# A change to a kernel

A Trainium2 kernel in raw Bass for eight cores. Each change is traced through the code before it is run; then its result is given, and at the end why.

## The inputs

From the reference program:

~~~python
D_MODEL = 1024
BATCH = 8
SEQ = 2048
DEPTH = 1
DEC_BATCH = 128
DEC_SEQ = 1
PAST_LEN = 16384
PAGE_SIZE = 128
D_MIX = D_MODEL
HEAD_DIM = 64
D_A = D_MIX // 2
D_B = D_MIX - D_A
N_GROUPS_A = D_A // HEAD_DIM
N_GROUPS_B = D_B // HEAD_DIM
K_A = 31
K_B = 3
D_FF = 2816
D_IN = 2 * D_A + 3 * D_B
LN_EPS = 1e-5
ALPHA = (2 * DEPTH) ** 0.25
BETA = (8 * DEPTH) ** -0.25
kernel_name = "hybrid_conformer_shortconv_decoder_step"
def setup_inputs(seed: int = 0) -> dict:
    key = jax.random.key(seed)
    ks = iter(jax.random.split(key, 32))
    f32 = jnp.float32
    def nrm(shape, scale):
        return jax.random.normal(next(ks), shape, f32) * scale
    def gain(shape):
        return 1.0 + nrm(shape, 0.02)
    L = DEPTH
    return {
        "x_prompt": nrm((BATCH, SEQ, D_MODEL), 1.0),
        "x_sample": nrm((DEC_BATCH, DEC_SEQ, D_MODEL), 1.0),
        "state_conv_a": nrm((L, DEC_BATCH, K_A - 1, D_A), 0.5),
        "state_conv_b": nrm((L, DEC_BATCH, K_B - 1, D_B), 0.5),
        "ln_f1_g": gain((L, D_MODEL)),
        "ln_f1_b": nrm((L, D_MODEL), 0.02),
        "f1_wg": nrm((L, D_MODEL, D_FF), D_MODEL ** -0.5),
        "f1_wu": nrm((L, D_MODEL, D_FF), D_MODEL ** -0.5),
        "f1_wd": nrm((L, D_FF, D_MODEL), BETA * D_FF ** -0.5),
        "w_in": nrm((L, D_MODEL, D_IN), D_MODEL ** -0.5),
        "b_in": nrm((L, D_IN), 0.02),
        "w_dw_a": nrm((L, K_A, D_A), K_A ** -0.5),
        "b_dw_a": nrm((L, D_A), 0.02),
        "ln_conv_g": gain((L, D_A)),
        "ln_conv_b": nrm((L, D_A), 0.02),
        "w_dw_b": nrm((L, K_B, D_B), K_B ** -0.5),
        "w_o": nrm((L, D_MIX, D_MODEL), BETA * D_MIX ** -0.5),
        "b_o": nrm((L, D_MODEL), 0.02),
        "ln_mix_g": gain((L, D_MODEL)),
        "ln_mix_b": nrm((L, D_MODEL), 0.02),
        "f2_wg": nrm((L, D_MODEL, D_FF), D_MODEL ** -0.5),
        "f2_wu": nrm((L, D_MODEL, D_FF), D_MODEL ** -0.5),
        "f2_wd": nrm((L, D_FF, D_MODEL), BETA * D_FF ** -0.5),
        "ln_f2_g": gain((L, D_MODEL)),
        "ln_f2_b": nrm((L, D_MODEL), 0.02),
    }
~~~

## The kernel

This version passes the check below. Parts that the changes do not touch are left out, as marked.

~~~python
import contextlib
import numpy as np
import concourse.bass as bass
import concourse.mybir as mybir
from concourse.bass_utils import run_bass_kernel_spmd
F32 = mybir.dt.float32
BF16 = mybir.dt.bfloat16
AF = mybir.ActivationFunctionType
ALU = mybir.AluOpType
AX = mybir.AxisListType
D = 1024
FF = 2816
# ... lines 13 to 17 left out
SEQ = 2048
NS = 16
KA = 31
KB = 3
NCORE = 8
BLK = 1024
# ... lines 24 to 26 left out
NWIN = 4
NXR = 5
NT = 17
NTOK = SEQ + NS
UW = 544
C_BIN = 0
C_WA = C_BIN + NIC
C_BA = C_WA + 4 * KA
C_LG = C_BA + 4
# ... lines 36 to 43 stand in the diff
    ENGS = ("pe", "act", "dve", "pool", "sp")
    def __init__(self, nc, stack):
        self.nc = nc
        self.stack = stack
        self.ops = []
        self.lastw = {}
        self.readers = {}
        self.dma_cnt = {}
        self.sems = {}
        self.eng_ops = {e: [] for e in self.ENGS}
# ... lines 54 to 57 left out
    def op(self, eng, fn, reads=(), writes=(), dma=None):
        o = _Op()
        o.eng = eng
        o.fn = fn
        o.inc = False
        o.waits = []
        o.count = 0
        oid = len(self.ops)
        deps = {}
        for r in reads:
            w = self.lastw.get(r)
            if w is not None:
                deps[w] = True
        for wt in writes:
            w = self.lastw.get(wt)
            if w is not None and w not in deps:
                deps[w] = False
            for rd in self.readers.get(wt, ()):
                if rd not in deps:
                    deps[rd] = False
        deps.pop(oid, None)
        o.deps = deps
        if dma is not None:
            self.dma_cnt[dma] = self.dma_cnt.get(dma, 0) + 16
            o.dma = (dma, self.dma_cnt[dma])
            self.sem(dma)
        else:
            o.dma = None
        for r in reads:
            self.readers.setdefault(r, []).append(oid)
        for wt in writes:
            self.lastw[wt] = oid
            self.readers[wt] = []
        o.idx = len(self.eng_ops[eng])
        self.eng_ops[eng].append(o)
        self.ops.append(o)
        return oid
    def finalize(self, final_wait_eng="sp"):
# ... lines 96 to 100 left out
        for o in self.ops:
# ... lines 102 to 120 left out
            for s, v in dma_w.items():
                seen_dma[e][s] = v
                o.waits.append(("dma", s, v))
            for f, idx in eng_w.items():
# ... lines 125 to 127 left out
                o.waits.append(("eng", f, prod))
# ... lines 129 to 137 left out
        def body_for(ename):
            def body(eng):
                for o in self.eng_ops[ename]:
# ... lines 141 to 145 left out
                    ins = o.fn(eng)
                    if o.dma is not None:
                        ins.then_inc(sems[o.dma[0]], 16)
                    elif o.inc:
                        ins.then_inc(esem[ename], 1)
# ... lines 151 to 160 left out
def build_nc():
    nc = bass.Bass("TRN2", target_bir_lowering=False)
    dt = nc.dram_tensor
    def din(name, shape):
        return dt(name, list(shape), F32, kind="ExternalInput").ap()
# ... lines 166 to 172 left out
    sca = din("sca", [NS * 30, DA])
    scb = din("scb", [NS * 2, DA])
    scat = din("scat", [128, 4 * NS * 30])
    scbt = din("scbt", [128, 4 * NS * 2])
    wgu = [din("wgu1", [NFC, 128, 2 * KC * 128]), din("wgu2", [NFC, 128, 2 * KC * 128])]
    wdd = [din("wd1", [FF, D]), din("wd2", [FF, D])]
    win = din("win", [NIC, 128, KC * 128])
    wod = din("wo", [D, D])
    lnbc = din("lnbc", [6, 128, D])
# ... lines 182 to 188 stand in the diff
    ys = dout("ys", [NS, D])
    nap = dout("nap", [128, 4, 30])
    nbp = dout("nbp", [128, 4, 2])
    nas = dout("nas", [NS * 29, DA])
    nasl = dout("nasl", [128, 4, NS])
    nbs = dout("nbs", [NS, DA])
    nbsl = dout("nbsl", [128, 4, NS])
    sca3 = sca.rearrange("(s j) c -> s j c", j=30)
    nas3 = nas.rearrange("(s j) c -> s j c", j=29)
    scb3 = scb.rearrange("(s j) c -> s j c", j=2)
    stack = contextlib.ExitStack()
    with stack:
        def sb(name, shape, dtype):
            return stack.enter_context(nc.sbuf_tensor("sb_" + name, list(shape), dtype))
        P = Prog(nc, stack)
# ... lines 204 to 210 stand in the diff
        xA = sb("xA", [128, 4, KC, 256], BF16)
        xB = sb("xB", [128, KC, NTOK - BLK], BF16)
        ring = sb("ring", [128, NSLOT, 2 * KC * 128], BF16)
        wring = sb("wring", [128, NWIN, KC * 128], BF16)
        wo = sb("wo", [128, KC, D], BF16)
        xr = sb("xr", [128, NXR, D], F32)
        xb = sb("xb", [128, 2, D], BF16)
        sg = sb("sg", [128, 2, 512], F32)
        stt = sb("stt", [128, 4, 2, 6], F32)
        mv = sb("mv", [128, 4, 4], F32)
        sttc = sb("sttc", [128, 4, 6], F32)
        mvc = sb("mvc", [128, 4, 4], F32)
        hbg = sb("hbg", [128, 4], F32)
        haloU = sb("haloU", [128, 4, 30], BF16)
# ... lines 225 to 227 left out
        accS = sb("accS", [128, 4, NS], F32)
# ... lines 229 to 236 left out
        WDC = 1024
        class Carve:
            def __init__(self, lo, hi):
                self.o, self.hi = lo, hi
# ... lines 241 to 245 left out
            def bf(self, n):
                a = RW[:, 2 * self.o:2 * self.o + n]
                self.o += (n + 1) // 2
                assert self.o <= self.hi, (self.o, self.hi)
                return a
        c0 = Carve(0, 5 * WDC)
        sgm = c0.f32(2 * 512).rearrange("p (s t) -> p s t", s=2)
# ... lines 253 to 259 stand in the diff
        accBS = c0.f32(4 * NS).rearrange("p (c t) -> p c t", c=4)
        c1 = Carve(5 * WDC, 11 * WDC)
        accA = c1.f32(8 * 512).rearrange("p (s c t) -> p s c t", s=2, c=4)
        catB = c1.bf(8 * 512).rearrange("p (s c t) -> p s c t", s=2, c=4)
        xnc = wring[:, 0:2, :].bitcast(F32)
        catA = wring[:, 2:4, :].rearrange("p s (c t) -> p (s c) t", c=2)
        WR = [("wring", i) for i in range(NWIN)]
        sgx = dgb[:, 0, 0:512].bitcast(F32)
# ... lines 268 to 272 left out
        ps = stack.enter_context(nc.psum_tensor("ps", [128, 8 * 512], F32))
        psb = ps[:].bitcast(BF16)
        def pst(b, n=1):
            return [("ps", b + i) for i in range(n)]
        def bank(b, n=512):
            return ps[:, b * 512:b * 512 + n]
        class Rot:
            def __init__(self, items):
                self.items, self.i = list(items), 0
            def __call__(self):
                v = self.items[self.i % len(self.items)]
# ... lines 284 to 290 stand in the diff
            ub.items, ub.i = list(items), 0
        sgr = Rot(range(2))
        sgmr = Rot(range(2))
        xrr = Rot(range(NXR))
        xbr = Rot(range(2))
        mvr = Rot(range(4))
        mvcr = Rot(range(4))
        dgr = Rot(range(2))
        def cc(col):
# ... lines 300 to 305 stand in the diff
            if tok0 >= BLK:
                return xB[:, k, tok0 - BLK:tok0 - BLK + n]
            (p, o) = divmod(tok0, 256)
            if o + n <= 256:
                return xA[:, p, k, o:o + n]
            assert o == 0 and n == 512
            return xA[:, p:p + 2, k, :]
        def xall(tok0, n):
            if tok0 >= BLK:
# ... lines 315 to 321 left out
        def fetch_wgu(i, parts=1):
            if i < len(wgu_seq):
# ... lines 324 to 326 left out
                for q in range(parts):
                    P.op("pool", lambda e, q=q: e.dma_start(out=ring[:, s, q * m:(q + 1) * m],
                                                            in_=wgu[w][f][:, q * m:(q + 1) * m], max_dma_last_dim=8192),
                         writes=[("ring", s, 0), ("ring", s, 1)] if parts == 1 else [("ring", s, q)],
                         dma="ring%d_%d" % (s, q))
# ... lines 332 to 358 left out
        def load_xr(t, src, rtok=()):
            rtok = list(rtok) + list(gate[0])
            s = xrr()
            n = tok(t)[1]
            P.op("sp", lambda e: e.dma_start(out=xr[:n, s, :], in_=src), reads=list(rtok), writes=[("xr", s)],
                 dma="xr_ld%d" % s)
            return s
# ... lines 366 to 373 left out
        def xpose_from(t, src, rtoks, bk):
            (tok0, n) = tok(t)
            def pe(e):
                for k in range(KC):
                    ins = e.transpose(out=psb[:, bk * 1024 + k * n: bk * 1024 + (k + 1) * n],
                                      in_=src[:n, k * 128:(k + 1) * 128], identity=ident_bf[:n, :n])
                return ins
# ... lines 381 to 393 left out
        def ln_head(t, s, bk, in_scale, eps, s2=None):
# ... lines 395 to 470 left out
        def store_xr(t, s, dst, wtok=()):
            n = tok(t)[1]
            P.op("sp", lambda e: e.dma_start(out=dst, in_=xr[:n, s, :]), reads=[("xr", s)], writes=list(wtok),
                 dma="xr_st%d" % s)
        def spill(which, t):
            (tok0, n) = tok(t)
            return xsp[which][tok0:tok0 + n, :]
# ... lines 478 to 500 left out
        def up_items(which, b, hooks=None):
# ... lines 502 to 525 left out
        def down(which, b, in_scale, eps, final, npar=0, aux=None):
            tl = [b * 8 + i for i in range(8)]
# ... lines 528 to 530 left out
            src = (lambda t: (x_src(t), ())) if which == 0 else (lambda t: (spill(1, t), [("x2", t)]))
            slots = {}
            pairs = {}
# ... lines 534 to 541 left out
            def mms(i, lo, hi, h_outer=False):
                t = tl[i]
                (tok0, n) = tok(t)
                l0 = tok0 - b * BLK
                yb = pairs[i]
                def pe(e, hs):
                    for f in range(lo, hi):
                        for h in hs:
                            ins = e.matmul(ps[:n, (yb + h) * 512:(yb + h + 1) * 512], lhsT=hT[:, f, l0:l0 + n],
                                           rhs=wd[:, f, h * 512:(h + 1) * 512], start=(f == 0), stop=(f == NFC - 1))
                    return ins
                def peq(e):
                    for f in range(lo, hi):
                        for j in range(4):
                            ins = e.matmul(ps[32 * j:32 * j + NS, yb * 512:yb * 512 + 256], lhsT=hT[:, f, l0:l0 + NS],
                                           rhs=wd[:, f, 256 * j:256 * j + 256], start=(f == 0), stop=(f == NFC - 1),
                                           tile_position=(0, 32 * j))
# ... lines 559 to 563 left out
                elif h_outer:
                    for a, n2, bk in ((0, 512, yb), (512, 256, yb + 1), (768, 256, 2)):
                        def pec(e, a=a, n2=n2, bk=bk):
                            for f in range(lo, hi):
                                ins = e.matmul(bank(bk, n2)[:n], lhsT=hT[:, f, l0:l0 + n],
# ... lines 569 to 577 left out
            for i, t in enumerate(tl):
# ... lines 579 to 585 left out
                    for c in range(0, NFC, 2):
                        mms(i, c, c + 2)
                else:
                    mms(i, 0, NFC, h_outer=(final and b == 1 and i == len(tl) - 1))
                while len(pend) > (1 if late is None else 0) and not final:
                    xpose(*pend.pop(0), tb())
# ... lines 592 to 598 stand in the diff
                def fin_tail(i, ctx):
                    t = tl[i]
                    if not final:
                        c = ln_tail2(ctx)
                        store_xr(t, slots[i], spill(0, t), [("x1", t)])
# ... lines 604 to 611 stand in the diff
                    pre(i + nsk)
                    continue
                if i == len(tl) - 1:
                    ctx = ln_head(t, slots[i], pairs[i], in_scale, eps)
                    return pend, lambda: pend.append(fin_tail(i, ctx))
                pend.append(fin(i))
                if late is not None:
                    pend.append(fin(*late))
                    late = None
                pre(i + nsk)
        def block_C(b):
            MC = ["RMC"]
            out = []
# ... lines 625 to 634 stand in the diff
            def proj(slot, tok0, n, bk):
                def pe(e):
                    for k in range(KC):
                        ins = e.matmul(bank(bk, n), lhsT=wring[:, slot, k * 128:(k + 1) * 128],
                                       rhs=xcol(k, tok0, n), start=(k == 0), stop=(k == KC - 1))
                    return ins
                P.op("pe", pe, reads=[("wring", slot)] + xtoks(tok0, n), writes=pst(bk))
            def tB(ch, p, sl):
                s1, s2 = sl
                P.op("dve", lambda e: e.tensor_copy(out=V[:, 0:2], in_=haloV[:, ch, :]),
                     reads=[("haloV", ch)] + MC, writes=["Vh"])
                for (tok0, n, pieces) in gs(p):
                    b1, b2, q = cb5(), cb5(), sgmr()
# ... lines 648 to 652 left out
                    for (lo, m, o) in pieces:
                        dst, wt = (VSb[:, ch, :], [("VS", ch)]) if o is None else (V[:, 2 + o:2 + o + m], halves("V", o, m))
# ... lines 655 to 668 left out
                if has_s(p):
                    cb3 = CB[:, ch, :].rearrange("p (s j) -> p s j", j=2)
                    P.op("dve", lambda e: e.tensor_scalar(out=accBS[:, ch, :], in0=cb3[:, :, 0], scalar1=cc(wb), scalar2=None,
                                                          op0=ALU.mult), reads=["CB", "cst"] + MC, writes=[("accBS", ch)])
                    P.op("dve", lambda e: e.scalar_tensor_tensor(
                        out=accBS[:, ch, :], in0=cb3[:, :, 1], scalar=cc(wb + 1), in1=accBS[:, ch, :],
                        op0=ALU.mult, op1=ALU.add), reads=["CB", "cst", ("accBS", ch)] + MC, writes=[("accBS", ch)])
                    P.op("dve", lambda e: e.scalar_tensor_tensor(
                        out=accBS[:, ch, :], in0=VSb[:, ch, :], scalar=cc(wb + 2), in1=accBS[:, ch, :],
# ... lines 678 to 686 stand in the diff
                    proj(s2, tok0, n, b2)
                    P.op("act", lambda e, n=n, b1=b1, q=q: e.activation(
                        out=sgm[:, q, :n], in_=bank(b1, n), func=AF.Tanh, scale=0.5, bias=hbg[:, ch:ch + 1]),
                        reads=pst(b1) + ["hbg"] + MC, writes=[("sgm", q)])
                    P.op("dve", lambda e, n=n, q=q: e.tensor_scalar(out=sgm[:, q, :n], in0=sgm[:, q, :n], scalar1=0.5,
# ... lines 692 to 751 stand in the diff
                        out=accS[:, ch, :], in0=USb[:, ch, :], scalar=cc(wa + 30), in1=redS[:, ch, :],
                        op0=ALU.mult, op1=ALU.add), reads=[("US", ch), ("redS", ch), "cst"] + MC, writes=[("accS", ch)])
                    P.op("dve", lambda e: e.tensor_scalar(out=accS[:, ch, :], in0=accS[:, ch, :], scalar1=cc(C_BA + ch),
                                                          scalar2=None, op0=ALU.add),
                         reads=[("accS", ch), "cst"], writes=[("accS", ch)])
            sl = {}
            def get(key, *fos):
                sl[key] = [next_win(fo) for fo in fos]
# ... lines 760 to 762 left out
            for ch in range(4):
# ... lines 764 to 777 left out
                def g0(ch=ch):
                    get("G", 8 + ch)
                    tG(ch, 0, sl["G"][0])
                def b1(ch=ch):
                    tB(ch, 1, sl["B"])
                    fw(2)
                    rep_in(ch, 1)
                def g1(ch=ch):
                    tG(ch, 1, sl["G"][0])
                    fw(1)
                out += [a0, a1]
# ... lines 789 to 795 stand in the diff
            b, par = u // 2, u % 2
            tl = [u * 4 + i for i in range(4)] + ([16] if u == 3 else [])
            nt = len(tl)
# ... lines 799 to 821 stand in the diff
                                                      op0=ALU.add), reads=[("mvc", m)], writes=[("vec", m)])
                P.op("pool", lambda e: e.tensor_tensor(out=mvc[:n, m, 2:3], in0=mvc[:n, m, 3:4], in1=neghalf[:n, 0:1],
                                                       op=ALU.pow), reads=[("vec", m), "neghalf"], writes=[("rsc", m)])
# ... lines 825 to 838 stand in the diff
                def pe(e):
                    for ch in range(4):
                        ins = e.transpose(out=ps[:, bk * 512 + ch * n: bk * 512 + (ch + 1) * n],
                                          in_=xnc[:n, sl, ch * 128:(ch + 1) * 128], identity=ident[:n, :n])
                    return ins
                P.op("pe", pe, reads=[("xnc", sl), "ident"] + WR, writes=pst(bk))
                for ch in range(4):
                    dst = catA[:, ch, l0(t):l0(t) + n] if t < 16 else catS[:, ch, :]
                    wt = ("catA", ch, t % 4) if t < 16 else ("catS", ch)
# ... lines 848 to 851 left out
            def S3(t):
# ... lines 853 to 857 left out
                def peq(e):
                    for k in (4, 5, 6, 7, 0, 1, 2, 3):
                        for j in range(4):
                            ins = e.matmul(ps[32 * j:32 * j + NS, 4 * 512:4 * 512 + 256], lhsT=catS[:, k, :],
                                           rhs=wo[:, k, 256 * j:256 * j + 256], start=(k == 4), stop=(k == 3),
                                           tile_position=(0, 32 * j))
                    return ins
                def pe(e):
                    for k in (4, 5, 6, 7, 0, 1, 2, 3):
                        for h in range(2):
                            ins = e.matmul(ps[:n, (4 + h) * 512:(5 + h) * 512], lhsT=lhs(k),
                                           rhs=wo[:, k, h * 512:(h + 1) * 512], start=(k == 4), stop=(k == 3))
                    return ins
                rt = [("catS", k) for k in range(8)] if t == 16 else \
                    [("catA", k, t % 4) for k in range(4)] + [("catB", (par, k), h) for k in range(4) for h in range(2)]
# ... lines 873 to 884 stand in the diff
                    xbs[k] = cast_xb(tl[k], xslot[k])
# ... lines 886 to 892 stand in the diff
                        s2 = quarter_gather(4)
                        def late(k=k, s2=s2):
                            ctxs[k] = ln_head(tl[k], xslot[k], 4, ALPHA, EPS, s2)
                            finish(k)
                        left.append(late)
                        left.append(lambda k=k: xpose(tl[k], xbs[k], tb()))
                for k in at(i, 5, True):
                    xpose(tl[k], xbs[k], mb())
                for k in at(i, 4, True):
                    xbs[k] = cast_xb(tl[k], xslot[k])
                for k in at(i, 3, True):
                    finish(k)
                for k in at(i, 2, True):
                    ctxs[k] = ln_head(tl[k], xslot[k], 4, ALPHA, EPS)
# ... lines 907 to 913 stand in the diff
            P.op("pool", lambda e: e.dma_start(out=wo[:, 2 * q:2 * q + 2, :],
                                               in_=wod[256 * q:256 * q + 256, :].rearrange("(k p) d -> p k d", p=128)),
                 writes=[("wo", q)], dma="wo%d" % q)
        left = []
        def mixer(b, w, pend, lead, gC, gE):
# ... lines 919 to 927 left out
            if b == 1:
                def outs():
                    for src, dst, rt, key in ((haloV, nbp, "haloV", "st_nbp"), (VSb, nbsl, "VS", "st_nbs1"),
                                              (lastU, nap, "lastU", "st_nap"), (USb, nasl, "US", "st_nas1")):
                        P.op("sp", lambda e, src=src, dst=dst: e.dma_start(out=dst, in_=src[:, :, :]),
                             reads=[(rt, c) for c in range(4)] + ["RMC"], dma=key)
                side.append((outs, 0.0))
            e_a, e_b = unit_E(2 * b), unit_E(2 * b + 1)
            loads = [lambda i=i: load_wd(w, i) for i in range(11)]
# ... lines 937 to 944 stand in the diff
            else:
                side[-2] = (side[-2][0], 0.0)
            side.append((lambda: ([mode(k) for k in WR], mode("RMC"), banks(0, 1, 2)), 0.0))
            side.append((ea.pop(0)[1], gC))
            order = []
            while ea and ea[0][0] != "B5":
                order.append(("a",) + ea.pop(0))
# ... lines 952 to 984 left out
        def sample_state():
# ... lines 986 to 992 left out
            def chan(ch):
# ... lines 994 to 997 left out
                P.op("dve", lambda e: e.tensor_reduce(out=redS[:, ch, :], in_=prod.rearrange("p (s j) -> p s j", j=30),
                                                      axis=AX.X, op=ALU.add), reads=["prod"] + hrow(20), writes=[("redS", ch)])
            out.append(lambda: [chan(ch) for ch in range(4)])
            return out
        def fetch_xt(j):
            t0, n, src = (BLK + 512 * j, 512, xtb[j]) if j < 2 else (SEQ, NS, xts)
# ... lines 1004 to 1018 left out
        P.op("act", lambda e: e.activation(out=dummy[0:1, 4:5], in_=dummy[0:1, 5:6], func=AF.Silu), reads=["dummy_act"],
             writes=["dummy_act2"])
        P.op("dve", lambda e: e.memset(haloU[:], 0.0), writes=[("haloU", c) for c in range(4)])
        P.op("dve", lambda e: e.memset(haloV[:], 0.0), writes=[("haloV", c) for c in range(4)])
        P.op("dve", lambda e: e.memset(neghalf[:], -0.5), writes=["neghalf"])
        for m in RMS:
# ... lines 1025 to 1031 stand in the diff
        def consts2():
            P.op("dve", lambda e: e.tensor_copy(out=ident_bf[:], in_=ident[:]), reads=["ident"], writes=["ident_bf"])
            P.op("dve", lambda e: e.tensor_scalar(out=hbg[:, :], in0=cst[:, C_BIN + 4:C_BIN + 8], scalar1=0.5, scalar2=None,
                                                  op0=ALU.mult), reads=["cst"], writes=["hbg"])
            P.op("dve", lambda e: e.scalar_tensor_tensor(out=lnp[:, :], in0=lnp[:, :], scalar=1.0 / ALPHA, in1=lnb[:, 1, :],
                                                         op0=ALU.mult, op1=ALU.add),
                 reads=["lnp", ("lnb", 1)], writes=["lnp"])
        banks(0, 1, 2, 3, 4, 5, 6)
        def warm(n):
            def pe(e):
                for _ in range(n):
                    ins = e.matmul(bank(7), lhsT=dgb[:, 0, 0:128], rhs=dgb[:, 0, 128:640], start=True, stop=True)
                return ins
# ... lines 1045 to 1064 left out
        ev.sort(key=lambda v: v[0])
# ... lines 1066 to 1087 left out
def _prep_weights(inputs):
# ... lines 1089 to 1099 left out
    ln = [inputs[k][0] for k in ("ln_f1_g", "ln_f1_b", "ln_mix_g", "ln_mix_b", "ln_f2_g", "ln_f2_b")]
    out["lnbc"] = np.ascontiguousarray(np.broadcast_to(np.stack(ln).astype(f32)[:, None, :], (6, 128, D)))
    cst = np.zeros((128, NCST), f32)
    cst[:, C_BIN:C_BIN + NIC] = np.asarray(inputs["b_in"][0], f32).reshape(NIC, 128).T
    wa = np.asarray(inputs["w_dw_a"][0], f32)
    cst[:, C_WA:C_WA + 4 * KA] = wa.reshape(KA, 4, 128).transpose(2, 1, 0).reshape(128, 4 * KA)
    cst[:, C_BA:C_BA + 4] = np.asarray(inputs["b_dw_a"][0], f32).reshape(4, 128).T
    cst[:, C_LG:C_LG + 4] = np.asarray(inputs["ln_conv_g"][0], f32).reshape(4, 128).T
# ... lines 1108 to 1125 stand in the diff
def kernel(**inputs):
    f32 = np.float32
    if "nc" not in _NC_CACHE:
        _NC_CACHE["nc"] = build_nc()
    nc = _NC_CACHE["nc"]
    shared = _prep_weights(inputs)
    x_prompt = np.asarray(inputs["x_prompt"], f32)
    x_sample = np.asarray(inputs["x_sample"], f32)
# ... lines 1134 to 1164 left out
~~~

## The check

Each version is built for the chip and then run in the instruction-level simulator with its race detector on. The run must end, and the outputs must be finite and agree with the reference within bounds. A version can fail by a data race, a semaphore race, a deadlock, NaN or inf, wrong values, a read of memory that it has not written, or a refusal by the build. The simulator fills memory that was never written with NaN and refuses most reads of bytes that still belong to an earlier tile.

## Change 1, to the kernel above

~~~diff
--- before.py
+++ after.py
@@ -36,8 +36,9 @@
 C_LB = C_LG + 4
 C_WB = C_LB + 4
 C_WP = C_WB + 4 * KB
-NCST = C_WP + 128
-R2W = 540
+C_BP = C_WP + 256
+NCST = C_BP + 8
+R2W = 268
 class _Op:
     __slots__ = ("eng", "fn", "deps", "dma", "idx", "inc", "waits", "count")
 class Prog:
@@ -182,7 +183,7 @@
     cstd = din("cst", [128, NCST])
     bod = din("bo", [1, D])
     identd = din("ident", [128, 128])
-    estkd = din("estk", [128, 4, 32])
+    estkd = din("estk", [128, 16])
     uscr = nc.dram_tensor("uscr", [2, 128, UW], BF16).ap()
     xsp = [nc.dram_tensor("x1s", [NT * 128, D], F32).ap(), nc.dram_tensor("x2s", [NT * 128, D], F32).ap()]
     yp = dout("yp", [SEQ, D])
@@ -204,7 +205,7 @@
         ident = sb("ident", [128, 128], F32)
         ident_bf = sb("ident_bf", [128, 128], BF16)
         cst = sb("cst", [128, NCST], F32)
-        E4 = sb("E4", [128, 4, 32], F32)
+        E16 = sb("E16", [128, 16], F32)
         dgb = sb("dgb", [128, 1, 8 * 128], BF16)
         lnp = sb("lnp", [128, D], F32)
         lnb = sb("lnb", [128, 2, D], F32)
@@ -253,7 +254,7 @@
         V = c0.f32(514)
         accB = c0.f32(512)
         U = c0.bf(2 * UW).rearrange("p (s t) -> p s t", s=2)
-        R2 = c0.bf(8 * R2W).rearrange("p (s g t) -> p s g t", s=2, g=4)
+        R2 = c0.bf(16 * R2W).rearrange("p (s g t) -> p s g t", s=2, g=8)
         lastU = c0.f32(4 * 30).rearrange("p (c t) -> p c t", c=4)
         USb = c0.f32(4 * NS).rearrange("p (c t) -> p c t", c=4)
         VSb = c0.f32(4 * NS).rearrange("p (c t) -> p c t", c=4)
@@ -284,7 +285,18 @@
                 self.i += 1
                 return v
         ub = Rot((0, 1, 2, 3))
-        mb = Rot((3, 6, 7))
+        class Spare:
+            def __init__(self):
+                self.used, self.n = {3: 0, 6: 0, 7: 0}, 0
+            def mark(self, *bks):
+                self.n += 1
+                for k in bks:
+                    self.used[k] = self.n
+            def __call__(self):
+                k = min(self.used, key=lambda k: (self.used[k], k))
+                self.mark(k)
+                return k
+        mb = Spare()
         cb5 = Rot((4, 5, 6, 7))
         tb = Rot((0, 1))
         def banks(*items):
@@ -300,6 +312,13 @@
             return cst[:, col:col + 1]
         def tok(t):
             return (t * 128, 128) if t < 16 else (2048, NS)
+        def prow(ap, t):
+            if t == 16:
+                return ap[2048:2048 + NS, :]
+            j = t // 2
+            return ap[256 * j:256 * j + 256, :].rearrange("(r f) d -> f r d", f=2)[t % 2]
+        def two(ap):
+            return ap.rearrange("p (i f) -> p i f", f=2)
         def xtoks(tok0, n):
             return [("xT", t) for t in range(NT) if tok(t)[0] < tok0 + n and tok(t)[0] + tok(t)[1] > tok0]
         def xcol(k, tok0, n):
@@ -592,7 +611,7 @@
                 for h in aux.get(i, ()):
                     h()
                 if final and b == 1 and i == len(tl) - 1:
-                    ln_parts(slots[i], pairs[i], in_scale, eps, yp[t * 128:(t + 1) * 128, :])
+                    ln_parts(slots[i], pairs[i], in_scale, eps, prow(yp, t))
                     continue
                 def fin(i, s2=None):
                     return fin_tail(i, ln_head(tl[i], slots[i], pairs[i], in_scale, eps, s2))
@@ -604,8 +623,7 @@
                         return (t, c)
                     ln_tail(ctx)
                     if final:
-                        (tok0, n) = tok(t)
-                        store_xr(t, slots[i], yp[tok0:tok0 + n, :] if t < 16 else ys[:, :])
+                        store_xr(t, slots[i], prow(yp, t) if t < 16 else ys[:, :])
                         return None
                 if t == 16:
                     late = (i, quarter_gather(pairs[i]))
@@ -625,10 +643,10 @@
             def gs(p):
                 tok0 = (2 * b + p) * 512
                 if b == 1 and p == 1:
-                    return [(tok0, 264, ((0, 264, 0),)), (tok0 + 264, 264, ((0, 248, 264), (248, NS, None)))]
+                    return [(tok0, 256, ((0, 256, 0),)), (tok0 + 256, 272, ((0, 256, 256), (256, NS, None)))]
                 return [(tok0, 512, ((0, 512, 0),))]
             def halves(name, o, m, p=None):
-                return [(name, h) if p is None else (name, p, h) for h in range(2) if (o < 264 if h == 0 else o + m > 264)]
+                return [(name, h) if p is None else (name, p, h) for h in range(2) if (o < 256 if h == 0 else o + m > 256)]
             def ME(p):
                 return ["RM5", "RM6"][p]
             has_s = lambda p: b == 1 and p == 1
@@ -678,9 +696,10 @@
                         op0=ALU.mult, op1=ALU.add), reads=[("VS", ch), "cst", ("accBS", ch)] + MC, writes=[("accBS", ch)])
             def tA(ch, p, sl):
                 s1, s2 = sl
-                P.op("dve", lambda e: e.tensor_copy(out=U[:, p, 0:30], in_=haloU[:, ch, :]),
+                Ud = U[:, p, :].rearrange("c (f i) -> c i f", f=2)
+                P.op("dve", lambda e: e.tensor_copy(out=Ud[:, 0:15, :], in_=two(haloU[:, ch, :])),
                      reads=[("haloU", ch)] + MC, writes=[("Uh", p)])
-                P.op("dve", lambda e: e.memset(U[:, p, 542:UW], 0.0), reads=MC, writes=[("Uz", p)])
+                P.op("dve", lambda e: e.memset(Ud[:, 271:272, :], 0.0), reads=MC, writes=[("Uz", p)])
                 for (tok0, n, pieces) in gs(p):
                     b1, b2, q = cb5(), cb5(), sgmr()
                     proj(s1, tok0, n, b1)
@@ -692,60 +711,71 @@
                                                                     scalar2=0.5, op0=ALU.mult, op1=ALU.add),
                          reads=[("sgm", q)] + MC, writes=[("sgm", q)])
                     for (lo, m, o) in pieces:
-                        dst, wt = (USb[:, ch, :], [("US", ch)]) if o is None else (U[:, p, 30 + o:30 + o + m], halves("U", o, m, p))
+                        dst, wt = (two(USb[:, ch, :]), [("US", ch)]) if o is None else \
+                            (Ud[:, 15 + o // 2:15 + (o + m) // 2, :], halves("U", o, m, p))
                         P.op("dve", lambda e, lo=lo, m=m, b2=b2, q=q, dst=dst: e.scalar_tensor_tensor(
-                            out=dst, in0=ps[:, b2 * 512 + lo:b2 * 512 + lo + m], scalar=cc(C_BIN + ch),
-                            in1=sgm[:, q, lo:lo + m], op0=ALU.add, op1=ALU.mult),
+                            out=dst, in0=two(ps[:, b2 * 512 + lo:b2 * 512 + lo + m]), scalar=cc(C_BIN + ch),
+                            in1=two(sgm[:, q, lo:lo + m]), op0=ALU.add, op1=ALU.mult),
                             reads=pst(b2) + [("sgm", q), "cst"] + MC, writes=wt)
-                        if has_s(p) and o == 264:
+                        if has_s(p) and o == 256:
                             P.op("dve", lambda e, b2=b2, q=q: e.scalar_tensor_tensor(
-                                out=lastU[:, ch, :], in0=ps[:, b2 * 512 + 218:b2 * 512 + 248], scalar=cc(C_BIN + ch),
-                                in1=sgm[:, q, 218:248], op0=ALU.add, op1=ALU.mult),
+                                out=lastU[:, ch, :], in0=ps[:, b2 * 512 + 226:b2 * 512 + 256], scalar=cc(C_BIN + ch),
+                                in1=sgm[:, q, 226:256], op0=ALU.add, op1=ALU.mult),
                                 reads=pst(b2) + [("sgm", q), "cst"] + MC, writes=[("lastU", ch)])
-                P.op("dve", lambda e: e.tensor_copy(out=haloU[:, ch, :], in_=U[:, p, 512:542]),
+                P.op("dve", lambda e: e.tensor_copy(out=two(haloU[:, ch, :]), in_=Ud[:, 256:271, :]),
                      reads=[("U", p, 1)] + MC, writes=[("haloU", ch)])
                 P.op("sp", lambda e: e.dma_start(out=uscr[p], in_=U[:, p, :]),
                      reads=[("U", p, 0), ("U", p, 1), ("Uh", p), ("Uz", p)] + MC, writes=[("uscr", p)], dma="us_%d" % p)
             def rep_in(ch, p):
-                src = uscr[p].rearrange("(g c) t -> c g t", g=4)
-                for s_ in range(4):
-                    P.op("sp", lambda e, s_=s_: e.dma_start(out=R2[32 * s_:32 * s_ + 32, p, :, :], in_=src[:, :, s_:s_ + R2W]),
-                         reads=[("uscr", p)] + MC, writes=[("R2", p, s_)], dma="r2_%d_%d" % (p, s_))
+                src = uscr[p].rearrange("(g c) (f i) -> f c g i", g=8, f=2)
+                for o in range(8):
+                    P.op("sp", lambda e, o=o: e.dma_start(out=R2[16 * o:16 * o + 16, p, :, :],
+                                                          in_=src[o % 2][:, :, o // 2:o // 2 + R2W]),
+                         reads=[("uscr", p)] + MC, writes=[("R2", p, o)], dma="r2_%d_%d" % (p, o))
             def tG(ch, p, s1):
                 for (tok0, n, pieces) in gs(p):
                     bk = cb5()
                     proj(s1, tok0, n, bk)
                     for (lo, m, o) in pieces:
                         if o is not None:
-                            dst, wt = catB[:, p, ch, o:o + m], halves("catB", o, m, (p, ch))
-                            a, rt = accB[:, o:o + m], ["accB", "RM7"] + MC
+                            j = m // 256
+                            dst = catB[:, p, ch, o:o + m].rearrange("p (j f i) -> p j i f", j=j, f=2)
+                            wt = halves("catB", o, m, (p, ch))
+                            a, rt = accB[:, o:o + m].rearrange("p (j i f) -> p j i f", j=j, f=2), ["accB", "RM7"] + MC
+                            y = ps[:, bk * 512 + lo:bk * 512 + lo + m].rearrange("p (j i f) -> p j i f", j=j, f=2)
                         else:
                             dst, wt = catS[:, 4 + ch, :], [("catS", 4 + ch)]
                             a, rt = accBS[:, ch, :], [("accBS", ch)] + MC
-                        P.op("dve", lambda e, lo=lo, m=m, bk=bk, dst=dst, a=a: e.scalar_tensor_tensor(
-                            out=dst, in0=ps[:, bk * 512 + lo:bk * 512 + lo + m], scalar=cc(C_BIN + 8 + ch), in1=a,
+                            y = ps[:, bk * 512 + lo:bk * 512 + lo + m]
+                        P.op("dve", lambda e, dst=dst, a=a, y=y: e.scalar_tensor_tensor(
+                            out=dst, in0=y, scalar=cc(C_BIN + 8 + ch), in1=a,
                             op0=ALU.add, op1=ALU.mult),
                             reads=pst(bk) + ["cst"] + rt, writes=wt)
             def tD0(ch):
-                wcol = C_WP + ch * 32
+                wcol = C_WP + ch * 64
                 P.op("dve", lambda e: e.tensor_tensor(
-                    out=dgb[:, 0, :].rearrange("p (q g c) -> p q g c", q=8, g=4),
-                    in0=E4[:, :, :].unsqueeze(1).to_broadcast([128, 8, 4, 32]),
-                    in1=cst[:, wcol:wcol + 32].rearrange("p (q g) -> p q g", q=8).unsqueeze(3).to_broadcast([128, 8, 4, 32]),
-                    op=ALU.mult), reads=["E4", "cst"], writes=[("dgb", 0)])
+                    out=dgb[:, 0, :].rearrange("p (a c f) -> p a c f", a=32, f=2),
+                    in0=E16[:, :].unsqueeze(1).unsqueeze(3).to_broadcast([128, 32, 16, 2]),
+                    in1=cst[:, wcol:wcol + 64].rearrange("p (a f) -> p a f", a=32).unsqueeze(2).to_broadcast([128, 32, 16, 2]),
+                    op=ALU.mult), reads=["E16", "cst"], writes=[("dgb", 0)])
             def tD(ch, p):
                 bk = cb5()
                 def pe(e):
-                    for q in range(8):
-                        for g_ in range(4):
-                            ins = e.matmul(ps[32 * g_:32 * g_ + 32, bk * 512:(bk + 1) * 512],
-                                           lhsT=dgb[:, 0, q * 128 + 32 * g_: q * 128 + 32 * g_ + 32],
-                                           rhs=R2[:, p, g_, 4 * q: 4 * q + 512],
-                                           start=(q == 0), stop=(q == 7), tile_position=(0, 32 * g_))
+                    for hh in range(2):
+                        for q in range(4):
+                            for g_ in range(4):
+                                g = 4 * hh + g_
+                                ins = e.matmul(ps[32 * g_:32 * g_ + 32, bk * 512 + 256 * hh:bk * 512 + 256 * hh + 256],
+                                               lhsT=dgb[:, 0, (q * 8 + g) * 32:(q * 8 + g) * 32 + 32],
+                                               rhs=R2[:, p, g, 4 * q: 4 * q + 256],
+                                               start=(q == 0), stop=(q == 3), tile_position=(0, 32 * g_))
                     return ins
-                P.op("pe", pe, reads=[("dgb", 0)] + [("R2", p, s_) for s_ in range(4)] + MC, writes=pst(bk))
-                P.op("act", lambda e: e.activation(out=accA[:, p, ch, :], in_=bank(bk), func=AF.Identity, bias=cc(C_BA + ch)),
-                     reads=pst(bk) + ["cst", ME(p)], writes=[("accA", p, ch)])
+                P.op("pe", pe, reads=[("dgb", 0)] + [("R2", p, o) for o in range(8)] + MC, writes=pst(bk))
+                for hh in range(2):
+                    P.op("act", lambda e, hh=hh: e.activation(
+                        out=accA[:, p, ch, 256 * hh:256 * hh + 256], in_=ps[:, bk * 512 + 256 * hh:bk * 512 + 256 * hh + 256],
+                        func=AF.Identity, bias=cc(C_BP + 2 * ch + hh)),
+                        reads=pst(bk) + ["cst", ME(p)], writes=[("accA", p, ch, hh)])
                 if has_s(p):
                     wa = C_WA + ch * KA
                     P.op("dve", lambda e: e.scalar_tensor_tensor(
@@ -789,7 +819,10 @@
                 if ch:
                     out += [lambda ch=ch: [tD(ch - 1, p) for p in range(2)], lambda: None]
                 out += [b0, g0, b1, g1]
-            out.append(lambda: tD(3, 0))
+            def d30():
+                cb5.i += cb5.i % 2
+                tD(3, 0)
+            out.append(d30)
             out.append(lambda: tD(3, 1))
             return out
         def unit_E(u):
@@ -799,23 +832,8 @@
             ME = ["RM5", "RM6"][par]
             l0 = lambda t: (t - u * 4) * 128
             xslot, ctxs, xbs, s1 = {}, {}, {}, {}
-            def S1(t):
-                n = tok(t)[1]
-                bk, m = mb(), mvcr()
-                if t < 16:
-                    srcs = [accA[:, par, ch, l0(t):l0(t) + 128] for ch in range(4)]
-                    rts = [("accA", par, ch) for ch in range(4)] + [ME]
-                else:
-                    srcs = [accS[:, ch, :] for ch in range(4)]
-                    rts = [("accS", ch) for ch in range(4)]
-                def pe(e):
-                    for ch in range(4):
-                        ins = e.transpose(out=ps[:n, bk * 512 + ch * 128: bk * 512 + (ch + 1) * 128], in_=srcs[ch],
-                                          identity=ident[:, :])
-                    return ins
-                P.op("pe", pe, reads=rts + ["ident"], writes=pst(bk))
-                pv = ps[:n, bk * 512:(bk + 1) * 512]
-                P.op("dve", lambda e: e.bn_stats(out=sttc[:n, m, :], in_=pv), reads=pst(bk), writes=[("sttc", m)])
+            def stats(n, pv, bks, m):
+                P.op("dve", lambda e: e.bn_stats(out=sttc[:n, m, :], in_=pv), reads=bks, writes=[("sttc", m)])
                 P.op("dve", lambda e: e.bn_aggr(out=mvc[:n, m, 0:2], in_=sttc[:n, m, :]),
                      reads=[("sttc", m)], writes=[("mvc", m)])
                 P.op("dve", lambda e: e.tensor_scalar(out=mvc[:n, m, 3:4], in0=mvc[:n, m, 1:2], scalar1=EPS, scalar2=None,
@@ -825,14 +843,38 @@
                 P.op("pool", lambda e: e.tensor_scalar(out=mvc[:n, m, 3:4], in0=mvc[:n, m, 0:1], scalar1=mvc[:n, m, 2:3],
                                                        scalar2=-1.0, op0=ALU.mult, op1=ALU.mult),
                      reads=[("mvc", m), ("rsc", m), ("vec", m)], writes=[("nmc", m)])
-                s1[t] = (bk, m)
+            def S1(t, pair=(6, 7)):
+                if t == 16:
+                    bk, bks = mb(), 1
+                    srcs = [accS[:, ch, :] for ch in range(4)]
+                    rts = [("accS", ch) for ch in range(4)]
+                else:
+                    bk, bks = pair[0], 2
+                    mb.mark(*[k for k in pair if k in mb.used])
+                    o = (t - u * 4) * 128 // 2
+                    srcs = [accA[:, par, ch, 256 * hh + o:256 * hh + o + 128] for ch in range(4) for hh in range(2)]
+                    rts = [("accA", par, ch, hh) for ch in range(4) for hh in range(2)] + [ME]
+                n = tok(t)[1]
+                def pe(e):
+                    for c, sv in enumerate(srcs):
+                        ins = e.transpose(out=ps[:n, bk * 512 + c * 128: bk * 512 + (c + 1) * 128], in_=sv, identity=ident[:, :])
+                    return ins
+                P.op("pe", pe, reads=rts + ["ident"], writes=pst(bk, bks))
+                if t == 16:
+                    m = mvcr()
+                    s1[t] = (ps[:n, bk * 512:(bk + 1) * 512], pst(bk), m)
+                    stats(n, *s1[t])
+                else:
+                    for f in range(2):
+                        pv = ps[:, bk * 512:(bk + 2) * 512].rearrange("p (c f) -> p f c", f=2)[:, f, :]
+                        s1[t + f] = (pv, pst(bk, 2), mvcr())
+                        stats(n, *s1[t + f])
             def S1b(t):
                 n = tok(t)[1]
-                (bk, m), sl = s1[t], t % 2
-                pv = ps[:n, bk * 512:(bk + 1) * 512]
+                (pv, bks, m), sl = s1[t], t % 2
                 P.op("act", lambda e: e.activation(out=xnc[:n, sl, :], in_=pv, func=AF.Identity,
                                                    scale=mvc[:n, m, 2:3], bias=mvc[:n, m, 3:4]),
-                     reads=pst(bk) + [("rsc", m), ("nmc", m)] + WR, writes=[("xnc", sl)])
+                     reads=bks + [("rsc", m), ("nmc", m)] + WR, writes=[("xnc", sl)])
             def S2(t):
                 n = tok(t)[1]
                 bk, sl = mb(), t % 2
@@ -873,12 +915,14 @@
                 P.op("pe", peq if t == 16 else pe, reads=rt + [("wo", q) for q in range(4)] + (["RM7"] + WR if t < 16 else []), writes=pst(4, 2))
             def at(i, d, prompt=False):
                 return [k for k in range(nt) if k + d == i and not (prompt and tl[k] == 16)]
-            def A(i):
+            def A(i, pair=(6, 7)):
                 for k in at(i, 1):
                     S2(tl[k])
                 for k in at(i, 0):
-                    S1(tl[k])
-                    xslot[k] = load_xr(tl[k], spill(0, tl[k]), [("x1", tl[k])])
+                    if tl[k] % 2 == 0:
+                        S1(tl[k], pair)
+                    x1t = [("x1", q) for q in ((tl[k] // 2 * 2, tl[k] // 2 * 2 + 1) if tl[k] < 16 else (16,))]
+                    xslot[k] = load_xr(tl[k], prow(xsp[0], tl[k]), x1t)
             def finish(k):
                 ln_tail(ctxs[k])
                 if tl[k] == 16:
@@ -886,7 +930,10 @@
                 store_xr(tl[k], xslot[k], spill(1, tl[k]), [("x2", tl[k])])
             def B(i):
                 for k in at(i, 0):
-                    S1b(tl[k])
+                    if tl[k] % 2 == 0:
+                        S1b(tl[k])
+                        if tl[k] < 16:
+                            S1b(tl[k] + 1)
                 for k in at(i, 2):
                     S3(tl[k])
                     if tl[k] == 16:
@@ -907,7 +954,7 @@
             out = []
             for i in range(9):
                 if i < nt + 1:
-                    out.append(("A%d" % i, lambda i=i: A(i)))
+                    out.append(("A%d" % i, lambda i=i, **kw: A(i, **kw)))
                 out.append(("B%d" % i, lambda i=i: B(i)))
             return out
         def load_wo(q):
@@ -937,8 +984,7 @@
             ea, eb = list(e_a), list(e_b)
             first = ea.pop(0)[1]
             def early():
-                mb.i = 2 if cb5.items[cb5.i % 4] == 6 else 1
-                first()
+                first(pair=(4, 5) if cb5.items[cb5.i % 4] == 7 else (6, 7))
             side.insert(len(side) - 1 - (1 if b == 1 else 0), (early, gC))
             if b == 0:
                 side[-1] = (side[-1][0], 0.0)
@@ -1025,7 +1071,7 @@
             mode(m)
         def consts():
             P.op("sp", lambda e: e.dma_start(out=cst[:], in_=cstd), reads=[("hT", 5, 1)], writes=["cst"], dma="c_cst")
-            P.op("sp", lambda e: e.dma_start(out=E4[:], in_=estkd), writes=["E4"], dma="c_e4")
+            P.op("sp", lambda e: e.dma_start(out=E16[:], in_=estkd), writes=["E16"], dma="c_e16")
             P.op("sp", lambda e: e.dma_start(out=ident[:], in_=identd), writes=["ident"], dma="c_ident")
             load_ln(0)
             P.op("sp", lambda e: e.dma_start(out=lnp[:, :], in_=bod.to_broadcast([128, D])), writes=["lnp"], dma="c_bo")
@@ -1108,18 +1154,19 @@
     cst[:, C_LB:C_LB + 4] = np.asarray(inputs["ln_conv_b"][0], f32).reshape(4, 128).T
     wb = np.asarray(inputs["w_dw_b"][0], f32)
     cst[:, C_WB:C_WB + 4 * KB] = wb.reshape(KB, 4, 128).transpose(2, 1, 0).reshape(128, 4 * KB)
-    wp = np.zeros((4, 32, 4, 8, 4), f32)
-    wa4 = wa.reshape(KA, 4, 4, 32)
-    for q in range(8):
-        for s_ in range(4):
-            j = 4 * q + s_
-            if j < KA:
-                wp[s_, :, :, q, :] = wa4[j].transpose(2, 0, 1)
-    cst[:, C_WP:C_WP + 128] = wp.reshape(128, 128)
+    wp = np.zeros((8, 16, 4, 4, 8, 2), f32)
+    wa5 = wa.reshape(KA, 4, 8, 16)
+    for q in range(4):
+        for o in range(8):
+            for f in range(2):
+                j = 8 * q + o - f
+                if 0 <= j < KA:
+                    wp[o, :, :, q, :, f] = wa5[j].transpose(2, 0, 1)
+    cst[:, C_WP:C_WP + 256] = wp.reshape(128, 256)
+    ba = np.asarray(inputs["b_dw_a"][0], f32).reshape(4, 2, 4, 16)
+    cst[:, C_BP:C_BP + 8] = np.repeat(ba.reshape(8, 64), 2, axis=1).T
     out["cst"] = cst
-    est = np.zeros((4, 32, 4, 32), f32)
-    est[:, np.arange(32), :, np.arange(32)] = 1.0
-    out["estk"] = np.ascontiguousarray(est.reshape(128, 4, 32))
+    out["estk"] = np.ascontiguousarray(np.tile(np.eye(16, dtype=f32), (8, 1)))
     out["bo"] = np.ascontiguousarray(np.asarray(inputs["b_o"], f32).reshape(1, D))
     out["ident"] = np.eye(128, dtype=f32)
     return out
~~~

### Trace

1. The diff, hunk by hunk.
- Constants: `C_WP` grows from 128 to 256 columns, `C_BP` adds 8, `R2W` goes 540 to 268.
- `estk` becomes [128,16]; `E4` becomes `E16`.
- `R2` becomes [128, 2, 8, 268] in bf16.
- `mb` becomes `Spare` over banks 3, 6, 7.
- `prow` and `two` are new; the final stores go through `prow`.
- `gs`/`halves` split at 256, not 264.
- `tA`: `U` is stored parity-split through `Ud`. `rep_in`: 8 DMAs per p.
- `tG`: `catB` is permuted. `tD0`/`tD`: new weights, two bank halves, two activations.
- `d30` aligns `cb5`. `S1` handles a tile pair in two banks; `S1b` runs twice. `A` takes `pair`; `early` picks it.
- Host: `wp`, `ba`, `estk`.

2. Space. `cst` gains 136 fp32 = 544 B per partition; `E16` saves 512 - 64 = 448 B. Net is +96 B. `R2` takes 2*8*268 = 4288 bf16 against 2*4*540 = 4320, so the `Carve` assert gets easier. The full total cannot be formed and growth is small.

3. `U` layout. `Ud[:, i, f]` is token 2i+f of 544. The halo fills i = 0..14 (30 tokens), data i = 15..270, the memset i = 271 (tokens 542, 543). Piece (0,256,0) writes 15..142, piece (0,256,256) writes 143..270. Every cell is written before `dma_start(out=uscr[p]...)`, which reads `Uh`, `Uz` and both halves. `haloU` copies i = 256..270, tokens 512..541, all in half 1. `halves(…,0,256)` gives only h=0 and `halves(…,256,256)` only h=1. Closed.

4. `gs(1)` at b=1: second group has n = 272, sample columns 256..271. `lastU` takes 226..255, the last 30 prompt tokens. `two(USb)` is [128,8,2], matching `two(ps[..16])`. Shapes agree.

5. `rep_in`. o=0: f=0, i 0..267. o=3: f=1, i 1..268. o=7: f=1, i 3..270, inside 272. Destination [16, 8, 268] equals the source [c, g, i]. Eight tokens `("R2",p,o)` are written, and `tD` reads all eight. Rewriting `uscr[p]` for the next channel waits on its readers through `P.op`. Eight semaphores are added; the total is in omitted code.

6. Does the convolution index match? Row o, tap block q, column i reads `U` token 2(i+4q+o//2)+o%2 = 2i+8q+o. Output token 2i+f with tap j needs 2i+f+j, hence j = 8q+o-f, the host's formula. q=0,o=0,f=1 gives j=-1 and q=3,o=7,f=0 gives 31; both stay zero. Last column 12+255 = 267 < 268. Data under the zero taps is finite. Closed.

7. Stationary operand. `dgb` column (q*8+g)*32+2c+f holds E16[16o+c',c]*cst[wcol+(q*8+g)*2+f]. `wp` (o,c,ch,q,g,f) flattens to ch*64+(q*8+g)*2+f. `wa5[j].transpose(2,0,1)` is (16,4,8), the shape of `wp[o,:,:,q,:,f]`. The operands have three free dims. `E16` is DMA-written under the name `"E16"`.

8. `tD` in PSUM. For hh=0 each quadrant runs q=0..3 in columns 0..255; then hh=1 opens with `start=True` in the same bank. Can that clear hh=0? The Trainium skill's PSUM page says the first matmul's flag clears bits over the bank, not data, and the hh=0 group is already complete. The four `g_` groups sit in different quadrants. The activations follow the whole PE op. Closed.

9. Row meaning and bias. Partition 32g_+2c+f of half hh is channel 64hh+16g_+c. `np.repeat(ba.reshape(8,64),2,axis=1).T` puts that bias at that partition, column 2ch+hh. Correct.

10. `S1` pair. t-4u=0 gives o=0; t-4u=2 gives o=128. Transpose index 2ch+hh lands at that*128+32g_+2c+f = 2*channel+f. The view `"p (c f) -> p f c"` takes parity f in channel order. Row r is token 256j+2r+f for tile t+f. Eight 128-column transposes fill two banks, none crossing a bank. The 512-element strided read spans two banks; the advanced-details page says TRN2 allows one instruction to read several PSUM banks.

11. Do the other sides share that row order? `catB` position 256j+128f+i holds token 256j+2i+f, the same. The residual uses `prow(xsp[0],t)` and depends on both `x1` tiles. `x2` keeps tile order permuted in store and load; the FFN works per token; `prow(yp,t)` restores rows. Tile 16 is natural everywhere. `down` for which=0 still spills naturally. How `ln_parts` slices its destination is left out, but the AP is still [128,1024].

12. Bank life from `S1` to `S1b`. At d30, `cb5.i` is made even: `tD(3,0)` takes 4 or 6, `tD(3,1)` takes 5 or 7. Next 7 selects pair (4,5); next 5 selects (6,7). The insertion index puts `early` between the two `tD`s for both b, so no overlap. In `A(i)`, `S2` calls `mb()` before `S1` marks 6 and 7, so the next `mb()` gives 3. Two `mb()` calls between b's A0 and B0 would reach 6; that merge is in omitted lines. Printed lines put every a-item before `B5` first, and each later a-item makes one `mb()` call, so plain alternation stays safe.

13. `xnc` slots. `B(0)` writes both; `S2(t)` comes in A(1), `S2(t+1)` in A(2), before `B(2)` rewrites. Between units, a's last `S2` is in A4, queued before `B5`, so ahead of b's B0 if b starts at that point. `mvcr` has 4 slots: two units' pairs at most. Closed.

14. Two engines on one pair of banks. `S1b(t)` on ACT reads banks 6 and 7 and waits on `("rsc", m)` and `("nmc", m)` of its own m; DVE may still be in `bn_stats` of tile t+1 on the same banks. `P.op` adds no edge between two readers. The PSUM page counts reads against reads as a collision on the chip. Is it a fault of this check? Neither access changes data, so the values stay right; it would count only if the detector tests reads against reads. That stays open as a risk. `B(i)` comes after `A(i)` in emission, and ACT also waits for the Pool chain, which narrows the overlap without ordering it.

15. Weighing. Layout algebra, tokens, zero taps and bank selection agree. The riskiest new access is the pair read in step 14: data order is closed by `reads=bks + [("rsc", m), ("nmc", m)]`, while same-bank reading by DVE and ACT is not. Next come the omitted merge order and the omitted semaphore count. The forecast is a pass, with a bank conflict as the main alternative.

Verdict before the run: it passes the check (chance of passing: 74 in 100).

### Result

The version was refused by the build.

~~~text
AssertionError: scalar_tensor_tensor: out lowers to [[22528, 128], [256, 2], [1, 128], [128, 2]], which has 3 free dimensions of more than one element; the compiler back end takes at most two besides the partition dimension (contiguous dimensions merge: slice or rearrange the operand so that they do, or issue one scalar_tensor_tensor per outer index) (the compiler back end: "ScalarTensorTensor instruction requires 2D or 3D inputs")
  line 1131, in build_nc: P.finalize()
  line 159, in finalize: block.vector(body_for("dve"))
  line 147, in body: ins = o.fn(eng)
  line 750, in <lambda>: P.op("dve", lambda e, dst=dst, a=a, y=y: e.scalar_tensor_tensor(
~~~

## Trying a fix

The message names the `out` of the `scalar_tensor_tensor` in `tG`: after the partition pair `[22528, 128]` come `[256, 2]`, `[1, 128]` and `[128, 2]`. They are the j, i and f of `"p (j f i) -> p j i f"`, which the change introduced. Where `gs(p)` gives the piece (0, 512, 0), j is 512 // 256 = 2, and the steps 256, 1, 128 cannot merge. This instruction takes two free dimensions. At 256 columns j is 1 and would pass. A repair can keep the permuted `catB` with one instruction per 256-column block; cutting `pieces` inside `tG` leaves projections and readers alone. In `tA` the output has only i and f, and `two(...)` inputs merge. `tD0` has three-dimensional inputs, but is a `tensor_tensor`, whose layout the Trainium skill's page on scalar operands gives as three 3-D patterns.

~~~diff
--- before.py
+++ after.py
@@ -737,11 +737,12 @@
                     bk = cb5()
                     proj(s1, tok0, n, bk)
-                    for (lo, m, o) in pieces:
+                    cut = [(lo + d, min(m, 256), None if o is None else o + d)
+                           for (lo, m, o) in pieces for d in range(0, m, 256)]
+                    for (lo, m, o) in cut:
                         if o is not None:
-                            j = m // 256
-                            dst = catB[:, p, ch, o:o + m].rearrange("p (j f i) -> p j i f", j=j, f=2)
+                            dst = catB[:, p, ch, o:o + m].rearrange("p (f i) -> p i f", f=2)
                             wt = halves("catB", o, m, (p, ch))
-                            a, rt = accB[:, o:o + m].rearrange("p (j i f) -> p j i f", j=j, f=2), ["accB", "RM7"] + MC
-                            y = ps[:, bk * 512 + lo:bk * 512 + lo + m].rearrange("p (j i f) -> p j i f", j=j, f=2)
+                            a, rt = two(accB[:, o:o + m]), ["accB", "RM7"] + MC
+                            y = two(ps[:, bk * 512 + lo:bk * 512 + lo + m])
                         else:
                             dst, wt = catS[:, 4 + ch, :], [("catS", 4 + ch)]
~~~

Each block's output now has i and f only, and `two(...)` gives both inputs the shape [128, 128, 2]. Blocks at 0 and 256 write halves 0 and 1 of `catB`, so `S3` still waits for both; the 16 sample columns stay one piece. No space or DMA semaphore is added, only a DVE instruction per 512-column piece. The main risks are faults hidden so far: the broadcast inputs of `tD0`, or the reads of one bank pair by DVE and ACT. Chance of passing: 72 in 100.

The patched version failed with a data race.

~~~text
PsumBankConflict: PSUM bank conflict (core 0): Activation READ(ps) and the earlier DVE READ(ps) both use PSUM bank 6, partitions 0-31, and nothing orders them: the earlier instruction is DVE instruction #290 and engine Activation is only synchronized with DVE instructions through #289. Two engines may not access one 2048-byte PSUM bank within the same 32-partition quadrant at the same time, reads included and whether or not their bytes overlap (here partitions 0-127 on DVE and 0-127 on Activation): the bank is one single-ported RAM per partition and the hardware does not arbitrate. On trn2 the NEFF runs to completion and NRT reports TRAINIUM_NC_ERROR_TYPE_PSUM_COLLISION (NRT_EXEC_COMPLETED_WITH_ERR, code 1004), a colliding read can return corrupted data and a colliding Activation or DVE write is mostly dropped; measured for every pairing of a PE write, an Activation read or write and a DVE read or write in one block, clean across quadrants and across banks. Order the two with a semaphore wait, or put them on different banks. (neuron-cc's scheduler fences such pairs, in a pass concour
~~~

### A second try, on top of the first

The first fault is gone: the patched version built and ran, and a fault that the refusal hid now shows. Step 14 describes it and leaves it open as a risk. `S1` issues `stats` for tile t, then for t+1, on the same two banks; one `stats` is three DVE operations ending in the `tensor_scalar` that writes `("vec", m)`. `S1b(t)` on ACT waits through Pool for that one, so DVE #289 is likely it, and #290, just behind, the `bn_stats` of tile t+1 reading bank 6. The message is cut at its end. The unpaired `S1` had one tile per bank, so no second `bn_stats` followed. A repair can order `S1b` behind both `bn_stats`. Reading the partner's `("sttc", m)` in `S1b` does that and keeps the pair layout.

~~~diff
--- before.py
+++ after.py
@@ -874,4 +874,5 @@
                 n = tok(t)[1]
                 (pv, bks, m), sl = s1[t], t % 2
+                bks = bks + ([("sttc", s1[t ^ 1][2])] if t < 16 else [])
                 P.op("act", lambda e: e.activation(out=xnc[:n, sl, :], in_=pv, func=AF.Identity,
                                                    scale=mvc[:n, m, 2:3], bias=mvc[:n, m, 3:4]),
~~~

The last writer of the partner's `("sttc", m)` is its `bn_stats`, or a later one if the slot was reused, so ACT now waits past both DVE reads. That write is always emitted earlier, so no cycle arises. The next transposes into the banks already wait for every reader. `tD` reads its bank on ACT alone and `tG` on DVE alone. Wrong values remain possible, since the outputs have not been compared yet. Chance of passing: 82 in 100.

The patched version passed the check.

The last run confirms both repairs under the check, values included; the patched version was not run on a chip. The patch cures the fault: `S1b` now follows both `bn_stats` of its pair. It gives up only the overlap of `S1b(t)` with the partner's `bn_stats`, which was the conflict. Issuing both `bn_stats` before the first tile's `bn_aggr` would be another place to mend. Naming #289 as the `tensor_scalar` was marked as likely.

## Why change 1 failed

The rule that decides the refusal comes from the message: `scalar_tensor_tensor` takes at most two free dimensions after contiguous ones have merged. Before the change the output was the plain slice `catB[:, p, ch, o:o + m]`, one contiguous run at any piece size.

The second fault has its own rule, which the Trainium skill's PSUM page states: two engines may not access one bank in the same quadrant at once, reads against reads included. `P.op` draws no edge between two readers of a name, so the bank names alone could not order them.

On a chip. The build refuses this version, so no program exists and nothing reaches a chip.

The trace in hindsight. Step 11 left out what the build refused. It followed "`catB` position 256j+128f+i" for values only and never counted the dimensions of `dst` as an operand of `scalar_tensor_tensor`. Step 7 counted free dimensions, but for the operands of `tD0`. Step 1 named the permutation and no later step tested its legality.

Step 14's suspicion was sound, and the first try's run reported it: the detector does test reads against reads. Its inference "Neither access changes data, so the values stay right" does not hold on a chip: the message and the PSUM page both say that colliding reads can return wrong data. The ACT wait for the Pool chain covered the statistics of tile t but not the `bn_stats` of tile t+1. The patched version closes that gap with the partner's `("sttc", m)` among the reads of `S1b`.

To carry over. When a change gives a `scalar_tensor_tensor` operand a new access pattern, write the step and count of each free dimension at the largest piece size, merge the contiguous ones, and check that at most two remain. When it changes which instructions touch a PSUM bank, also check that any two accesses from different engines to one bank and quadrant are ordered, reads against reads included.
